# A change to a kernel

A Trainium2 kernel in raw Bass. Each change is traced through the code before it is run; then its result is given, and at the end why.

## The inputs

From the reference program:

~~~python
D_MODEL = 1024
BATCH = 1
SEQ = 256
DEPTH = 2
FOURIER_WIDTH = D_MODEL // 2
FOURIER_GROUPS = 4
CONV_WIDTH = D_MODEL // 2
CONV_KERNEL = 31
HEAD_DIM = 64
N_Q_HEADS = D_MODEL // HEAD_DIM
N_KV_HEADS = N_Q_HEADS // 4
WINDOW = 128
BLOCK = 128
ROPE_THETA = 10000.0
N_EXPERTS = 16
EXPERT_FF = D_MODEL
CAPACITY_FACTOR = 2
EPS = 1e-6
N_EVEN = (DEPTH + 1) // 2
N_ODD = DEPTH // 2
F32 = jnp.float32
D_FF = 2816
Q_BLOCK = 128
N_BRANCH = 3
SB_HEADS = 8
SB_HD = 64
MLA_HEADS = 8
MLA_NOPE = 64
MLA_ROPE = 32
MLA_V = 64
MLA_Q_LORA = 256
MLA_KV_LORA = 128
NSA_HEADS = 8
NSA_GROUPS = 2
NSA_REP = NSA_HEADS // NSA_GROUPS
NSA_HD = 64
CMP_LEN = 32
CMP_STRIDE = 16
CMP_HIDDEN = 128
SLC_LEN = 64
SLC_TOPK = 16
SLC_Q_CHUNK = 64
WIN = 512
FORCE_SCORE = 1e3
NEG_INF = -1e30
SB_W = SB_HEADS * SB_HD
NSA_KV_W = NSA_GROUPS * NSA_HD
N_IN = sum(IN_SIZES)
_drawn_inputs = setup_inputs
def setup_inputs(seed=0):
    out = dict(first_inputs(seed))
    for name, value in second_inputs(seed + 1).items():
        if name != "x":
            out[name + "_2"] = value
    return out
def setup_inputs(seed=0):
    import zlib
    import numpy as np
    out = dict(_drawn_inputs(seed))
    spreads = {}
    factors = {'mix_norm_g': 7.908,
     'ffn_norm_g': 4.654,
     'conv_b': 5.565,
     'conv_ln_g': 8.0,
     'conv_ln_b': 8.0,
     'attn_sink': 8.0,
     'router_b': 8.0,
     'mla_q_norm_2': 8.0,
     'mla_kv_norm_2': 5.108,
     'mla_qk_gain_q_2': 8.0,
     'mla_qk_gain_k_2': 8.0,
     'nsa_q_gain_2': 8.0,
     'nsa_k_gain_2': 8.0}
    for name, (base, spread) in spreads.items():
        noise = np.random.default_rng([zlib.crc32(name.encode()), seed]).standard_normal(out[name].shape)
        drawn = base * np.exp(spread * noise) if base else spread * noise
        out[name] = __import__('jax').numpy.asarray(drawn.astype(out[name].dtype))
    for name, factor in factors.items():
        out[name] = (out[name] * factor).astype(out[name].dtype)
    return out
~~~

## The kernel

This version passes the check below. Parts that the changes do not touch are left out, as marked.

~~~python
import math
import numpy as np
import concourse.bass as bass
from concourse import mybir
from concourse.alu_op_type import AluOpType as ALU
F32 = mybir.dt.float32
I32 = mybir.dt.int32
F32R = mybir.dt.float32r
ACT = mybir.ActivationFunctionType
AX = mybir.AxisListType
P = 128
S = 256
TT = S // P
D = 1024
KT = D // P
EPS = 1e-6
NEG = -1e30
N_EXP, CAP = 16, 32
GRP = P // CAP
N_GRP = N_EXP // GRP
D_FF = 2816
FT = D_FF // P
CONV_K, CONV_CH = 31, 512
PAD = CONV_K // 2
HD = 64
CMP_N = (S - 32) // 16 + 1
C_SBQ, C_SBK, C_SBV, C_CQ, C_CKV, C_KR = 0, 512, 1024, 1536, 1792, 1920
# ... lines 28 to 34 stand in the diff
    def __init__(self, trips, parent):
        self.trips, self.parent = trips, parent
        self.items, self.base, self.per, self.i = [], {}, {}, None
class Op:
    def __init__(self, engine, emit, waits, loop, lane=None):
        self.engine, self.emit, self.waits, self.loop = engine, emit, waits, loop
# ... lines 41 to 43 left out
        self.at = 0
class Prev:
    def __init__(self, op):
        self.op = op
class Queues:
# ... lines 49 to 51 left out
        self.top = Loop(1, None)
        self.cur = self.top
        self.last = {}
        self.pending = {}
        self.sems = {}
    def add(self, engine, emit, after=(), chain=False, lane=None):
        waits = [w for w in after if w is not None]
        if chain and self.last.get(engine):
            waits.append(self.last[engine])
        waits += self.pending.pop(engine, [])
        op = Op(engine, emit, waits, self.cur, lane)
# ... lines 63 to 66 left out
    def pe(self, emit, after=()):
        return self.add("pe", emit, after)
    def act(self, emit, after=(), chain=True):
        return self.add("act", emit, after, chain)
    def dve(self, emit, after=(), chain=True):
        return self.add("dve", emit, after, chain)
    def pool(self, emit, after=(), chain=True):
        return self.add("pool", emit, after, chain)
    def dma(self, lane, out, in_, after=(), engine="sp"):
        e = self.engines[engine]
        return self.add(engine, lambda: e.dma_start(out(), in_()), after, lane=lane)
    def fence(self):
        for e in ("pe", "act", "dve", "pool"):
            self.pending[e] = [op for n, op in self.last.items() if n != "sp"]
    def loop(self, trips):
        return _Body(self, trips)
    def finish(self):
        def mark(node):
            for it in node.items:
                if type(it) is Loop:
                    mark(it)
                else:
                    for w in it.waits:
# ... lines 90 to 104 left out
        for lane in self.top.per:
            self.sems[lane] = self.nc.alloc_semaphore("s_" + lane)
        for name in self.engines:
            self.put_out(name, self.top, {}, ())
    def value(self, w, active):
# ... lines 110 to 122 left out
        assert const >= 0, ("negative wait", op.lane, const)
        return const, terms
    def put_out(self, name, node, seen, active):
        eng = self.engines[name]
        for it in node.items:
# ... lines 128 to 137 left out
            for w in it.waits:
# ... lines 139 to 151 left out
            if it.signals:
                ins.then_inc(self.sems[it.lane], it.step)
# ... lines 154 to 169 left out
        self.freed = []
        self.held = False
        self.first = None
class Ring:
    def __init__(self, q, tensor):
        self.q = q
        self.slots = [Slot(tensor[:, n, :], f"w{n}") for n in range(N_SLOT)]
        self.n, self.limit = 0, N_SLOT
    def load(self, *pieces):
        while self.slots[self.n].held:
            self.n = (self.n + 1) % self.limit
        slot = self.slots[self.n]
        slot.held = True
        self.n = (self.n + 1) % self.limit
        after, tok = list(slot.freed), None
        for view, src in pieces:
            tok = self.q.dma(slot.lane, lambda view=view: view(slot.ap), src, after)
            if after is not None and self.q.cur is not self.q.top and slot.first is None:
                slot.first = tok
            after = []
        return slot, tok
    def free(self, slot, op):
        if op.engine == "pe":
            op.lane = "freed"
        slot.freed = [op]
        slot.held = False
# ... lines 196 to 199 left out
    def leave(self):
        assert self.n == self.start
        for s in self.slots:
            s.first.waits.append(Prev(s.freed[0]))
# ... lines 204 to 259 left out
COLS = [("c", 8), ("mix_norm_g", 16), ("ffn_norm_g", 16), ("ada_b", 96), ("conv_w", 124), ("conv_b", 4),
        ("conv_ln_g", 4), ("conv_ln_b", 4), ("ffn1_norm_2", 16), ("mix_norm_2", 16), ("ffn2_norm_2", 16),
        ("mla_q_norm_2", 4), ("mla_kv_norm_2", 2), ("cmp_pos_k_2", 64), ("cmp_pos_v_2", 64)]
ROWS = [("attn_sink", 16), ("router_b", 32), ("mla_qk_gain_q_2", 192), ("mla_qk_gain_k_2", 192),
        ("nsa_q_gain_2", 128), ("nsa_k_gain_2", 128)]
def _offsets(parts):
    out, at = {}, 0
# ... lines 267 to 286 left out
def build(nc, A, consts, n_col, n_row, dbg=None):
    q = Queues(nc)
    pe, act, dve, pool = q.pe, q.act, q.dve, q.pool
    T, V, C, G = nc.tensor, nc.vector, nc.scalar, nc.gpsimd
    def sb(name, *shape, dt=F32):
        return nc.alloc_sbuf_tensor(name, [P, *shape], dt)
    ring_at = -(-nc.sbuf_base // 32) * 32
    ring_sb = sb("ring", N_SLOT, SLOT)
# ... lines 295 to 303 stand in the diff
    off = {}
    at = 0
    for name, a in consts.items():
        off[name] = (at, a.shape[1])
        at += a.shape[1]
    const_sb = sb("const_sb", at)
    col_off, _ = _offsets(COLS)
    row_off, _ = _offsets(ROWS)
# ... lines 312 to 318 stand in the diff
    def K(name):
        a, n = off[name]
        return const_sb[:, a:a + n]
    def col(name, a=0, n=None):
        o, full = col_off[name]
        return col_sb[:, o + a:o + a + (n or full - a)]
    def row(name, a=0, n=None):
        o, full = row_off[name]
# ... lines 327 to 332 stand in the diff
        if len(shape) == 1:
            return v
        return v.rearrange(f"p ({' '.join(names)}) -> p {' '.join(names)}", **dict(zip(names, shape[:-1])))
    top, lent = [0], [0]
    def take(*shape, rounded=False):
        a, n = top[0], int(np.prod(shape))
        top[0] += n
        assert top[0] <= ARENA, ("arena", top[0])
        return shaped((arena_r if rounded else arena)[:, a:a + n], shape)
    def borrow(*shape, rounded=False):
# ... lines 343 to 347 left out
        flat = ring_sb[:, N_SLOT - LENT:, :].rearrange("p n c -> p (n c)")
        return shaped(flat[:, a:a + n], shape)
    ident = K("ident")
    def mm(out, lhsT, rhs, start, stop, after=(), **kw):
# ... lines 352 to 358 stand in the diff
    def ts(out, a, s1, s2=None, op0=ALU.mult, op1=None, after=(), **kw):
        if op1 is None:
            return dve(lambda: V.tensor_scalar(out, a, s1, None, op0), after, **kw)
        return dve(lambda: V.tensor_scalar(out, a, s1, s2, op0, op1), after, **kw)
    def stt(out, a, s, b, op0, op1, after=(), **kw):
        return dve(lambda: V.scalar_tensor_tensor(out, a, s, b, op0, op1), after, **kw)
    def cp(out, a, after=(), **kw):
        return dve(lambda: V.tensor_copy(out, a), after, **kw)
    def red(out, a, op, after=(), **kw):
        return dve(lambda: V.tensor_reduce(out, a, AX.X, op), after, **kw)
    def af(out, a, f, after=(), chain=True, **kw):
        return act(lambda: C.activation(out, a, f, **kw), after, chain)
    def wide(ap, n):
        return ap.unsqueeze(1).broadcast_to([ap.shape[0], n, ap.shape[1]])
    def deep(ap, n):
        return ap.unsqueeze(2).broadcast_to([ap.shape[0], ap.shape[1], n])
# ... lines 375 to 386 left out
    def normalise():
        ready = q.last["dve"]
        a = af(xn[:, 0, :], x[:, 0, :], ACT.Square, [ready], accum_out=stat[:, 0:1])
        dve(lambda: V.tensor_tensor_reduce(out=xn[:, 1, :], in0=x[:, 1, :], in1=x[:, 1, :], scale=1.0, scalar=0.0,
                                           op0=ALU.mult, op1=ALU.add, accum_out=stat[:, 1:2]))
        ts(stat[:, 2:4], stat[:, 0:2], 1.0 / D, EPS, ALU.mult, ALU.add, [a])
        af(stat[:, 2:4], stat[:, 2:4], ACT.Sqrt, [q.last["dve"]])
        r = dve(lambda: V.reciprocal(stat[:, 4:6], stat[:, 2:4]), [q.last["act"]])
        return [af(xn[:, 0, :], x[:, 0, :], ACT.Copy, [r], scale=stat[:, 4:5]),
                ts(xn[:, 1, :], x[:, 1, :], stat[:, 5:6])]
    def to_hT(done, scale, shift=None, parts=None, whole=True):
        src, dst = xn, hT
        freed = {}
# ... lines 400 to 424 left out
    def split(high, low, src, after=()):
        a = af(high, src, ACT.Copy, after, chain=False)
        return tt(low, src, high.bitcast(F32), ALU.subtract, [a], chain=False)
    def mm3(out, lhsT, rhs, start, stop, after=()):
        mm(out, lhsT[0], rhs[0], start, False, after)
        mm(out, lhsT[0], rhs[1], False, False)
        return mm(out, lhsT[1], rhs[0], False, stop)
    class Cut:
# ... lines 433 to 438 stand in the diff
            self.n += 1
# ... lines 440 to 465 stand in the diff
            b = banks[n % 2]
            for half in range(2):
                slot, tok = ring.load((lambda s: s.rearrange("p (k n) -> p k n", k=4),
                                       lambda w=w, n=n, half=half: w[half * 512:(half + 1) * 512, n * 512:(n + 1) * 512]
                                       .rearrange("(k p) n -> p k n", p=P)))
                for k in range(4):
                    m = mm(psum[32 * k:32 * k + 32, b, :], cond[:, half * 4 + k, :],
                           slot.ap[:, k * 512:(k + 1) * 512], half == 0, half == 1,
                           [tok, cond_ready, evac.get(b)], tile_position=(0, 32 * k))
                ring.free(slot, m)
                yield
            evac[b] = af(part[:, n, :], psum[:, b, :], ACT.Copy, [m], chain=False)
        done = q.last["act"]
        flat = part.rearrange("p a b -> p (a b)")
        bias = A["ada_b"][layer, which:which + 1]
# ... lines 481 to 489 stand in the diff
            half = slice(n * 512, (n + 1) * 512)
            mm(psum[:, banks[1], :], one, part[:, 4 + n, :], True, False, [q.last["act"]])
# ... lines 492 to 547 stand in the diff
        for t in range(TT):
            for k in range(KT):
                m = mm(psum[:, 0, t * 16:t * 16 + 16], hT[:, k, t * P:(t + 1) * P],
                       slot.ap[:, k * 16:(k + 1) * 16], k == 0, k == KT - 1, [tok])
        ring.free(slot, m)
        tt(aff, psum[:, 0, 0:32].rearrange("p (t e) -> p t e", t=TT), wide(row("router_b", layer * 16, 16), TT),
           ALU.add, [m])
# ... lines 555 to 566 stand in the diff
            a, b = bufs[r % 2], bufs[(r + 1) % 2]
            top8 = stat[0:N_EXP, 16 + 8 * r:24 + 8 * r]
            dve(lambda top8=top8, a=a: V.max(top8, a[0:N_EXP, :]))
# ... lines 570 to 572 left out
        dve(lambda: V.tensor_tensor_scan(slotT[0:N_EXP, :], work[0:N_EXP, :], work2[0:N_EXP, :], 0.0, ALU.add, ALU.add))
        tt(slotT[0:N_EXP, :], slotT[0:N_EXP, :], work[0:N_EXP, :], ALU.mult)
        ts(slotT[0:N_EXP, :], slotT[0:N_EXP, :], -1.0, op0=ALU.add)
# ... lines 576 to 591 stand in the diff
                freed[b] = af(out, src, ACT.Identity, [m, sel_ready], chain=False, scale=gain_col[:, k:k + 1],
                              bias=mods[1][:, k:k + 1])
            else:
# ... lines 595 to 604 stand in the diff
                m = tp(psum[:, 4 + g // 2, (g % 2) * S + t * P:(g % 2) * S + (t + 1) * P],
# ... lines 606 to 611 stand in the diff
        wg, wu, wd = A["moe_w_gate"], A["moe_w_up"], A["moe_w_down"]
        ring.enter()
        with q.loop(N_GRP) as L:
# ... lines 615 to 632 left out
            restage = cp(stage, xg[:, 1], [m_up], chain=False)
            restage.emit = lambda: V.tensor_copy(stage, xg[:, bass.ds(L.i + 1, 1)].rearrange("p a k c -> p (a k) c"))
            for n in range(2):
                a = af(gated[:, n * 512:(n + 1) * 512], psum[:, n, :], ACT.Silu, [m_gate])
                h = tt(hid[:, n * 512:(n + 1) * 512], psum[:, 2 + n, :], gated[:, n * 512:(n + 1) * 512], ALU.mult,
                       [a, m_up])
                for k in range(4 * n, 4 * n + 4):
# ... lines 640 to 647 stand in the diff
                if it.engine == "pe" and "pe" not in first:
# ... lines 649 to 666 stand in the diff
            pass
    def weave(background, steps, *streams):
# ... lines 669 to 678 left out
        bufs = [(room(4, S), room(2, 4, P), room(32)) for _ in range(2)]
# ... lines 680 to 764 left out
    def rope(dst1, dst2, s1, s2, cos, sin, t1, t2):
        tt(t1, s1, cos, ALU.mult)
        tt(t2, s2, sin, ALU.mult)
        tt(dst1, t1, t2, ALU.subtract)
# ... lines 769 to 782 stand in the diff
                for h in range(2)]
# ... lines 784 to 791 stand in the diff
        conv2 = take(4, S)
        sig = take(4, S)
        mid = take(4, 2, 2 * P)
        msq = take(S)
# ... lines 796 to 810 stand in the diff
            elif f < 8:
                freed[b] = cp(conv[:, f - 4, :], psum[:, b, 0:S], [m], chain=False)
# ... lines 813 to 850 left out
        done = q.last["dve"]
        for ch in range(4):
            a = af(conv[:, ch, :], conv2[:, ch, :], ACT.Silu, [done], scale=col("conv_ln_g", ch, 1),
                   bias=col("conv_ln_b", ch, 1), chain=False)
# ... lines 855 to 857 left out
        ring.take_back()
        add_gated([0, 1, 2, 3], m, 0)
        q.fence()
# ... lines 861 to 868 stand in the diff
        qT, kT, oT = take(8, S), take(4, S), take(8, S)
        mark = top[0]
        raw = take(TT, 1536)
# ... lines 872 to 882 left out
        for part in (c1, c2, c3):
            stt(ang, r, -part, ang, ALU.mult, ALU.add)
        ts(ang, ang, math.pi, -math.pi, ALU.min, ALU.max)
        af(sin, ang, ACT.Sin, [q.last["dve"]])
# ... lines 887 to 904 stand in the diff
        for t in range(TT):
            v4 = raw[:, t, 0:D].rearrange("p (h d) -> p h d", d=HD)
# ... lines 907 to 909 left out
            k4 = raw[:, t, D:D + 256].rearrange("p (h d) -> p h d", d=HD)
            rope(kdup[:, t, :, 0, 0:32], kdup[:, t, :, 0, 32:64], k4[:, :, 0:32], k4[:, :, 32:64],
                 wide(cos[:, t, :], 4), wide(sin[:, t, :], 4), t1[:, 0:4], t2[:, 0:4])
# ... lines 913 to 918 stand in the diff
                src = qr[:, t, k * P:(k + 1) * P] if k < 8 else kdup[:, t, k - 8].rearrange("p a d -> p (a d)")
                m = tp(psum[:, b, t * P:(t + 1) * P], src, [ready, fr[b] if k >= 4 else None])
# ... lines 921 to 926 left out
        top[0] = mark
# ... lines 928 to 947 left out
    def swiglu(layer, norm, wi, wo):
        top[0], lent[0] = 0, 0
        wi, wo = A[wi][layer], A[wo][layer]
        cut = Cut(borrow)
        hT_high = borrow(KT, S, rounded=True)
        silu, hid = borrow(S), borrow(2, S)
        hT_low = take(KT, S, rounded=True)
        hid_high, hid_low = take(FT, S, rounded=True), take(FT, S, rounded=True)
# ... lines 956 to 997 stand in the diff
        w = A["w_in_2"][layer]
        cut = Cut(take)
        hT_high, hT_low = take(KT, S, rounded=True), take(KT, S, rounded=True)
        top[0] = 0
        oT = take(3, 4, S)
# ... lines 1003 to 1009 left out
        merge = borrow(3, TT, D)
        low = borrow(TT, 416)
# ... lines 1012 to 1015 left out
        q.fence()
# ... lines 1017 to 1041 stand in the diff
            cut.read[buf] = m
# ... lines 1043 to 1056 stand in the diff
        slot, tok = ring.load(cols_chunk(w, C_GATE, 24))
        for t in range(TT):
            for k in range(KT):
# ... lines 1060 to 1341 left out
        top[0], lent[0] = mark_prep, mark_sb
# ... lines 1343 to 1360 left out
        top[0], lent[0] = mark_o, 3 * TT * D
        cut = Cut(take)
# ... lines 1363 to 1402 stand in the diff
        lent[0] = 3 * TT * D
        yT_high, yT_low = borrow(KT, S, rounded=True), borrow(KT, S, rounded=True)
        fr = {}
        for k in range(KT):
            b = 4 + k % 4
# ... lines 1408 to 1418 stand in the diff
            q.dma("dbg_" + name, lambda: dbg[name].rearrange("(t p) d -> p t d", p=P), lambda: x[:, :, :],
                  [q.last["dve"]])
            q.dve(lambda: V.memset(stat[:, 0:1], 0.0), [q.cur.items[-1]])
# ... lines 1422 to 1440 stand in the diff
    for t in range(TT):
        ring.free(slot, tt(x[:, t, :], xn[:, t, :], slot.ap[:, 0:D], ALU.mult, [tok, *done]))
# ... lines 1443 to 1445 left out
    for layer in range(2):
# ... lines 1447 to 1469 left out
    A = {}
    for n, a in arrays.items():
        A[n] = nc.dram_tensor("in_" + n, a.shape, mybir.dt.from_np(a.dtype), kind="ExternalInput").ap()
# ... lines 1473 to 1479 left out
    A = declare(nc, arrays)
# ... lines 1481 to 1483 left out
~~~

## The check

Each version is built for the chip and then run in the instruction-level simulator with its race detector on. The run must end, and the outputs must be finite and agree with the reference within bounds. A version can fail by a data race, a semaphore race, a deadlock, NaN or inf, wrong values, a read of memory that it has not written, or a refusal by the build. The simulator fills memory that was never written with NaN and refuses most reads of bytes that still belong to an earlier tile.

## Change 1, to the kernel above

~~~diff
--- before.py
+++ after.py
@@ -28,7 +28,7 @@
 C_NQ, C_CK, C_CV, C_SK, C_SV, C_WK, C_WV, C_GATE, C_MERGE = 1952, 2464, 2592, 2720, 2848, 2976, 3104, 3232, 3256
 SLOT = 2048
 N_SLOT = 12
-STEPS_A = (1, 1, 2)
+STEPS_A = (1, 1, 3)
 STEPS_B = (1, 1, 2)
 STEPS_C = 1
 class Loop:
@@ -295,9 +295,11 @@
     ring = Ring(q, ring_sb)
     x = sb("x", TT, D)
     xn = sb("xn", TT, D)
+    hT_at = -(-nc.sbuf_base // 32) * 32
     hT = sb("hT", KT, S)
     gates_b = [sb(f"gate_b{n}", D) for n in range(2)]
     mods = [sb(f"mod_cols{n}", 16) for n in range(2)]
+    mods_ahead = sb("mods_ahead", 24)
     gain_col = sb("gain_col", 8)
     cond = sb("cond", KT, 32)
     stat = sb("stat", 64)
@@ -312,7 +314,7 @@
     col_sb = sb("col_sb", n_col)
     row_sb = sb("row_sb", n_row)
     pos_i = sb("pos_i", TT, dt=I32)
-    ARENA = 15100
+    ARENA = 15076
     arena_at = -(-nc.sbuf_base // 32) * 32
     arena = sb("arena", ARENA)
     psum = nc.alloc_psum_tensor("psum", [P, 8, 512], F32)
@@ -327,6 +329,7 @@
         return row_sb[:, o + a:o + a + (n or full - a)]
     LENT = 6
     arena_r = nc.alloc_sbuf_tensor_at("arena_r", [P, ARENA], F32R, offset=arena_at)
+    hT_r = nc.alloc_sbuf_tensor_at("hT_r", [P, TT, D], F32R, offset=hT_at)
     lent_r = nc.alloc_sbuf_tensor_at("lent_r", [P, LENT * SLOT], F32R, offset=ring_at + (N_SLOT - LENT) * SLOT * 4)
     def shaped(v, shape):
         names = "abcd"[:len(shape)]
@@ -352,7 +355,6 @@
         return pe(lambda: T.matmul(out, lhsT, rhs, start=start, stop=stop, **kw), after)
     def tp(out, in_, after=()):
         k = in_.shape[0]
-        b = in_.start_partition if False else 0
         return pe(lambda: T.transpose(out, in_, ident[0:k, 0:k]), after)
     def tt(out, a, b, op, after=(), **kw):
         return dve(lambda: V.tensor_tensor(out, a, b, op), after, **kw)
@@ -433,6 +435,7 @@
         def __init__(self, room):
             self.bufs = [(room(SLOT, rounded=True), room(SLOT, rounded=True)) for _ in range(2)]
             self.read = [None, None]
+            self.ready = [None, None]
             self.n = 0
         def load(self, *pieces):
             b = self.n % 2
@@ -440,26 +443,47 @@
             slot, tok = ring.load(*pieces)
             done = split(*self.bufs[b], slot.ap, [tok, self.read[b]])
             ring.free(slot, done)
-            return b, done
+            self.ready[b] = [done, done]
+            return b
+        def load_half(self, *pieces):
+            slot, tok = ring.load(*pieces)
+            high, low = self.bufs[0]
+            half = slice(0, SLOT // 2)
+            self.ready[0] = [split(high[:, half], low[:, half], slot.ap[:, half], [tok])]
+            self.n, self.begun = 1, (slot, tok)
+        def other_half(self):
+            slot, tok = self.begun
+            high, low = self.bufs[0]
+            half = slice(SLOT // 2, SLOT)
+            done = split(high[:, half], low[:, half], slot.ap[:, half], [tok])
+            ring.free(slot, done)
+            self.ready[0].append(done)
+            return 0
         def part(self, b, at, n):
             return tuple(v[:, at:at + n] for v in self.bufs[b])
-    def in_turn(cut, pieces):
-        nxt = cut.load(*pieces[0])
+        def wait(self, b, at, n):
+            return self.ready[b][(at + n - 1) // (SLOT // 2)]
+    def in_turn(cut, pieces, begun=False):
+        nxt = cut.other_half() if begun else cut.load(*pieces[0])
         for n in range(len(pieces)):
             cur, nxt = nxt, cut.load(*pieces[n + 1]) if n + 1 < len(pieces) else None
             yield cur
+    def rows_piece_product(cut, buf, high, low, k0, kt, banks, after=()):
+        ks = (k0, k0 + 1)
+        order = [(k, b) for k in ks for b in range(4)] if k0 + 2 < kt else [(k, b) for b in range(4) for k in ks]
+        ms = {}
+        for k, b in order:
+            tok_t = slice(b // 2 * P, (b // 2 + 1) * P)
+            at = (k - k0) * D + (b % 2) * 512
+            ms[b] = mm3(psum[:, banks[b], :], (high[:, k, tok_t], low[:, k, tok_t]), cut.part(buf, at, 512),
+                        k == 0, k == kt - 1, [cut.wait(buf, at, 512), *after])
+        cut.read[buf] = ms[3]
+        return ms
     def rows_product(cut, pieces, high, low, banks, after=()):
-        last = 2 * len(pieces) - 1
-        for p2, (buf, ready) in enumerate(in_turn(cut, pieces)):
-            for k in (2 * p2, 2 * p2 + 1):
-                for t in range(TT):
-                    for n in range(2):
-                        tok_t = slice(t * P, (t + 1) * P)
-                        m = mm3(psum[:, banks[t * 2 + n], :], (high[:, k, tok_t], low[:, k, tok_t]),
-                                cut.part(buf, (k % 2) * D + n * 512, 512), k == 0, k == last, [ready, *after])
-            cut.read[buf] = m
-        return m
-    def modulation(layer, which, part, banks):
+        for n, buf in enumerate(in_turn(cut, pieces)):
+            ms = rows_piece_product(cut, buf, high, low, 2 * n, 2 * len(pieces), banks, after)
+        return ms
+    def modulation(layer, which, part, banks, keep=None):
         w = A["ada_w"][layer, which]
         evac = {}
         for n in range(6):
@@ -481,9 +505,17 @@
         slot, tok = ring.load((lambda s: s[0:1, 0:2 * D], lambda: bias[:, 0:2 * D]),
                               (lambda s: s[32:33, 0:D], lambda: bias[:, 2 * D:3 * D]))
         one = K("pick")
-        for k in range(16):
+        for k in range(24 if keep is not None else 16):
+            r = 32 * (k // 16)
             mm(psum[:, banks[0], k:k + 1], flat[:, k * P:(k + 1) * P], one[:, 0:1], True, False, [done])
-            m = mm(psum[:, banks[0], k:k + 1], slot.ap[0:1, k * P:(k + 1) * P], one[0:1, 0:1], False, True, [tok])
+            m = mm(psum[:, banks[0], k:k + 1], slot.ap[r:r + 1, (k % 16) * P:(k % 16 + 1) * P], one[r:r + 1, 0:1],
+                   False, True, [tok])
+            if k % 8 == 7:
+                yield
+        if keep is not None:
+            af(keep[:, :], psum[:, banks[0], 0:24], ACT.Copy, [m], chain=False)
+            ring.free(slot, m)
+            return
         af(mods[which][:, :], psum[:, banks[0], 0:16], ACT.Copy, [m], chain=False)
         yield
         for n in range(2):
@@ -492,56 +524,50 @@
             m = mm(psum[:, banks[1], :], one[32:33, :], slot.ap[32:33, half], False, True)
             af(gates_b[which][:, half], psum[:, banks[1], :], ACT.Copy, [m], chain=False)
         ring.free(slot, m)
-    def modulated(layer, which, norm_name, parts=None, whole=True):
-        stt(gain_col[:, :], mods[which][:, 8:16], 1.0, col(norm_name, layer * 8, 8), ALU.add, ALU.mult,
+    def spread(gate, columns, tmp, banks):
+        c = cp(tmp, deep(columns, P))
+        for k in range(KT):
+            m = mm(psum[:, banks[k // 4], (k % 4) * P:(k % 4 + 1) * P], tmp[:, k, :], ident, True, True, [c])
+        for n in range(2):
+            af(gate[:, n * 512:(n + 1) * 512], psum[:, banks[n], :], ACT.Copy, [m], chain=False)
+    def modulated(layer, which, norm_name, parts=None, first=None, mod_cols=None):
+        mod_cols = mods[which] if mod_cols is None else mod_cols
+        stt(gain_col[:, :], mod_cols[:, 8:16], 1.0, col(norm_name, layer * 8, 8), ALU.add, ALU.mult,
             [q.last["act"]])
-        return to_hT(normalise(), gain_col, mods[which], parts, whole)
-    def add_gated(banks, m, which):
+        done = normalise()
+        if first:
+            first()
+        return to_hT(done, gain_col, mod_cols, parts)
+    def add_gated(banks, ms, which):
         for t in range(TT):
             for n in range(2):
                 half = slice(n * 512, (n + 1) * 512)
-                tt(xn[:, t, half], psum[:, banks[t * 2 + n], :], gates_b[which][:, half], ALU.mult, [m], chain=False)
-        for t in range(TT):
+                r = tt(xn[:, t, half], psum[:, banks[t * 2 + n], :], gates_b[which][:, half], ALU.mult,
+                       [ms[t * 2 + n]], chain=False)
             tt(x[:, t, :], x[:, t, :], xn[:, t, :], ALU.add)
+        return r
     def rows_piece(w, k0, nk, width=D):
         return (lambda s: s[:, 0:nk * width].rearrange("p (k n) -> p k n", k=nk),
                 lambda: w[k0 * P:(k0 + nk) * P, :].rearrange("(k p) n -> p k n", p=P))
-    def rows_chunk(w, k0, nk):
-        return ring.load(rows_piece(w, k0, nk))
     def cols_chunk(w, c0, n, nk=KT, at=0):
         return (lambda s: s[:, at:at + nk * n].rearrange("p (k n) -> p k n", k=nk),
                 lambda: w[:, c0:c0 + n].rearrange("(k p) n -> p k n", p=P))
-    def project_rows(w, kt, lhsT, banks, after=()):
-        for k0 in range(0, kt, 2):
-            nk = min(2, kt - k0)
-            slot, tok = rows_chunk(w, k0, nk)
-            for k in range(k0, k0 + nk):
-                for t in range(TT):
-                    for n in range(2):
-                        m = mm(psum[:, banks[t * 2 + n], :], lhsT(k, t),
-                               slot.ap[:, (k - k0) * D + n * 512:(k - k0) * D + (n + 1) * 512],
-                               k == 0, k == kt - 1, [tok, *after])
-            ring.free(slot, m)
-        return m
-    def feature_major(slot, tok, width, c, bank_ap, src=None, kt=KT, after=(), at=0):
-        src = hT if src is None else src
-        for k in range(kt):
-            m = mm(bank_ap, slot.ap[:, at + k * width + c:at + k * width + c + P], src[:, k, :], k == 0, k == kt - 1,
-                   [tok, *after])
-        ring.free(slot, m)
-        return m
-    def experts(layer):
-        top[0] = 0
+    def experts(layer, background):
         xg = take(N_GRP + 1, KT, P)
+        y = take(D)
+        xn_high = shaped(arena_r[:, top[0]:top[0] + TT * D], (TT, D))
+        xn_low = hT_r[:, :, :]
         stage = take(KT, P)
         hid = take(D)
         hidT = take(KT, P)
         gated = hid
-        y = take(N_GRP, D)
-        slotT, work, work2, affT = (y[:, 0, n * S:(n + 1) * S] for n in range(4))
+        slotT, work, work2, affT = (y[:, n * S:(n + 1) * S] for n in range(4))
         aff = take(TT, N_EXP)
+        at = top[0]
         sel = take(TT, N_EXP, CAP)
-        ret = take(N_GRP, S)
+        sel_r = shaped(arena_r[:, at:top[0]], (TT, N_EXP, CAP))
+        ret = take(N_GRP + 1, S)
+        ret_now = take(S)
         slot_tok = take(TT, N_EXP)
         slot, tok = ring.load((lambda s: s[:, 0:KT * N_EXP].rearrange("p (k n) -> p k n", k=KT),
                                lambda: A["router_w"][layer].rearrange("(k p) n -> p k n", p=P)))
@@ -555,12 +581,17 @@
         red(stat[:, 8:10], aff, ALU.max)
         tt(aff, aff, deep(stat[:, 8:10], N_EXP), ALU.subtract)
         af(aff, aff, ACT.Exp, [q.last["dve"]])
+        for t in range(TT):
+            next(background, None)
+            xn_cut = split(xn_high[:, t, :], xn_low[:, t, :], xn[:, t, :])
         red(stat[:, 10:12], aff, ALU.add, [q.last["act"]])
         dve(lambda: V.reciprocal(stat[:, 12:14], stat[:, 10:12]))
         tt(aff, aff, deep(stat[:, 12:14], N_EXP), ALU.mult)
         for t in range(TT):
             m = tp(psum[0:N_EXP, 1, t * P:(t + 1) * P], aff[:, t, :], [q.last["dve"]])
         cp(affT[0:N_EXP, :], psum[0:N_EXP, 1, 0:S], [m])
+        for _ in range(8):
+            next(background, None)
         cp(work[0:N_EXP, :], affT[0:N_EXP, :])
         bufs = [work, work2]
         for r in range(CAP // 8):
@@ -576,16 +607,19 @@
         for t in range(TT):
             m = tp(psum[:, 2, t * 16:t * 16 + 16], slotT[0:N_EXP, t * P:(t + 1) * P], [q.last["dve"]])
         cp(slot_tok, psum[:, 2, 0:32].rearrange("p (t e) -> p t e", t=TT), [m])
+        for _ in range(2):
+            next(background, None)
         for t in range(TT):
-            tt(sel[:, t], deep(slot_tok[:, t, :], CAP), wide(K("iota"), N_EXP), ALU.is_equal)
+            tt(sel_r[:, t], deep(slot_tok[:, t, :], CAP), wide(K("iota"), N_EXP), ALU.is_equal)
         sel_ready = q.last["dve"]
-        flat = sel.rearrange("p t e c -> p t (e c)")
+        flat, flat_r = (v.rearrange("p t e c -> p t (e c)") for v in (sel, sel_r))
         freed = {}
         for k in range(KT):
             b = k % 4
             for t in range(TT):
-                m = mm(psum[:, b, :], xn[:, t, k * P:(k + 1) * P], flat[:, t, :], t == 0, t == TT - 1,
-                       [sel_ready, freed.get(b)])
+                mm(psum[:, b, :], xn_high[:, t, k * P:(k + 1) * P], flat_r[:, t, :], t == 0, False,
+                   [sel_ready, freed.get(b)])
+                m = mm(psum[:, b, :], xn_low[:, t, k * P:(k + 1) * P], flat_r[:, t, :], False, t == TT - 1)
             out = xg[:, 0:N_GRP, k, :]
             src = psum[:, b, :].rearrange("p (g c) -> p g c", g=N_GRP)
             if k % 2:
@@ -595,10 +629,10 @@
                 freed[b] = ts(out, src, gain_col[:, k:k + 1], mods[1][:, k:k + 1], ALU.mult, ALU.add, [m], chain=False)
         gathered = [q.last["act"], q.last["dve"]]
         pool(lambda: G.memset(xg[:, N_GRP], 0.0))
-        padded = q.last["pool"]
+        pool(lambda: G.memset(ret[:, N_GRP], 0.0))
         gathered_m = m
         for t in range(TT):
-            tt(sel[:, t], sel[:, t], deep(aff[:, t, :], CAP), ALU.mult, [gathered_m])
+            tt(sel[:, t], sel_r[:, t].bitcast(F32), deep(aff[:, t, :], CAP), ALU.mult, [gathered_m])
         sel_gated = q.last["dve"]
         for g in range(N_GRP):
             for t in range(TT):
@@ -606,6 +640,8 @@
                        flat[:, t, g * P:(g + 1) * P], [sel_gated])
         for h in range(2):
             cp(ret[:, 2 * h:2 * h + 2, :], psum[:, 4 + h, :].rearrange("p (g s) -> p g s", g=2), [m])
+        cp(ret_now, ret[:, 0, :])
+        run(background)
         cp(stage, xg[:, 0], gathered)
         q.fence()
         staged0 = q.last["dve"]
@@ -640,8 +676,13 @@
                     m = tp(psum[:, 4 + n, (k % 4) * P:(k % 4 + 1) * P], hid[:, k * P:(k + 1) * P], [h])
                 e = cp(hidT[:, 4 * n:4 * n + 4, :], psum[:, 4 + n, :].rearrange("p (k c) -> p k c", k=4), [m])
             m_down = matrix(wd, hidT, (6, 7), ad + [e])
-            e0 = act(lambda: C.activation(y[:, bass.ds(L.i, 1), 0:512].rearrange("p a n -> p (a n)"), psum[:, 6, :], ACT.Copy), [m_down])
-            e1 = dve(lambda: V.tensor_copy(y[:, bass.ds(L.i, 1), 512:D].rearrange("p a n -> p (a n)"), psum[:, 7, :]), [m_down])
+            e0 = af(y[:, 0:512], psum[:, 6, :], ACT.Copy, [m_down])
+            e1 = cp(y[:, 512:D], psum[:, 7, :], [m_down])
+            back = [mm(psum[:, b, :], ret_now[:, b // 2 * P:(b // 2 + 1) * P], y[:, (b % 2) * 512:(b % 2 + 1) * 512],
+                       True, True, [e0, e1]) for b in range(4)]
+            added = add_gated([0, 1, 2, 3], back, 1)
+            ret_next = cp(ret_now, ret[:, 1], [back[3]], chain=False)
+            ret_next.emit = lambda: V.tensor_copy(ret_now, ret[:, bass.ds(L.i + 1, 1)].rearrange("p a c -> p (a c)"))
             ag.append(0)
             first = {}
             for it in L.items:
@@ -649,18 +690,11 @@
                     first["pe"] = it
                 if it.engine == "act" and "act" not in first:
                     first["act"] = it
-            first["pe"].waits += [Prev(restage), Prev(h)]
+            first["pe"].waits += [Prev(ret_next)]
             first["act"].waits += [Prev(h)]
-            first_down = [it for it in L.items if it.engine == "pe"][-GRP * KT * 2]
+            first_down = [it for it in L.items if it.engine == "pe"][-GRP * KT * 2 - len(back)]
             first_down.waits += [Prev(e0), Prev(e1)]
-            a_first_hid = [it for it in L.items if it.engine == "dve"]
         ring.leave()
-        for t in range(TT):
-            for n in range(2):
-                for g in range(N_GRP):
-                    m = mm(psum[:, t * 2 + n, :], ret[:, g, t * P:(t + 1) * P], y[:, g, n * 512:(n + 1) * 512],
-                           g == 0, g == N_GRP - 1, [q.last["act"], q.last["dve"]])
-        add_gated([0, 1, 2, 3], m, 1)
         q.fence()
     def run(steps):
         for _ in steps:
@@ -769,14 +803,6 @@
         tt(t1, s2, cos, ALU.mult)
         tt(t2, s1, sin, ALU.mult)
         tt(dst2, t1, t2, ALU.add)
-    def token_major(slots, width, banks, after=()):
-        for s, (slot, tok) in enumerate(slots):
-            for k in range(4):
-                for t in range(TT):
-                    m = mm(psum[:, banks[t], 0:width], hT[:, s * 4 + k, t * P:(t + 1) * P],
-                           slot.ap[:, k * width:(k + 1) * width], s + k == 0, s * 4 + k == KT - 1, [tok, *after])
-            ring.free(slot, m)
-        return m
     def tm_slots(w, c0, width):
         return [ring.load((lambda s: s[:, 0:4 * width].rearrange("p (k n) -> p k n", k=4),
                            lambda h=h: w[h * 512:(h + 1) * 512, c0:c0 + width].rearrange("(k p) n -> p k n", p=P)))
@@ -784,8 +810,10 @@
     def fourier_conv(cut, parts):
         top[0] = 0
         high, low = parts
-        in_ready = [q.last["act"], q.last["dve"]]
         w = A["fc_w_in"][0]
+        tiles = [4, 5, 8, 9, 6, 7, 10, 11, 0, 1, 2, 3]
+        pieces = [[cols_chunk(w, f * P, 2 * P)] for f in tiles[::2]]
+        in_ready = modulated(0, 0, "mix_norm_g", parts, lambda: cut.load_half(*pieces[0]))
         uf = take(4, S)
         glu = take(4, S + 2 * PAD)
         conv = take(4, S)
@@ -796,15 +824,15 @@
         rstd = take(S)
         pool(lambda: G.memset(glu, 0.0))
         freed = {}
-        tiles = [4, 5, 8, 9, 6, 7, 10, 11, 0, 1, 2, 3]
-        weights = in_turn(cut, [[cols_chunk(w, f * P, 2 * P)] for f in tiles[::2]])
+        weights = in_turn(cut, pieces, begun=True)
         for n, f in enumerate(tiles):
             if n % 2 == 0:
-                buf, ready = next(weights)
+                buf = next(weights)
             b = n % 8
             for k in range(KT):
-                m = mm3(psum[:, b, 0:S], cut.part(buf, k * 2 * P + (n % 2) * P, P), (high[:, k, :], low[:, k, :]),
-                        k == 0, k == KT - 1, [ready, *in_ready, freed.get(b)])
+                at = k * 2 * P + (n % 2) * P
+                m = mm3(psum[:, b, 0:S], cut.part(buf, at, P), (high[:, k, :], low[:, k, :]),
+                        k == 0, k == KT - 1, [cut.wait(buf, at, P), *in_ready, freed.get(b)])
             cut.read[buf] = m
             if f < 4:
                 freed[b] = af(uf[:, f, :], psum[:, b, 0:S], ACT.Copy, [m], chain=False)
@@ -861,8 +889,11 @@
     def windowed(cut, parts):
         top[0] = 0
         high, low = parts
-        in_ready = [q.last["act"], q.last["dve"]]
         w = A["attn_w_qkv"][0]
+        pieces = [[(lambda s: s.rearrange("p (k n) -> p k n", k=4),
+                    lambda n=n, h=h: w[h * 512:(h + 1) * 512, n * 512:(n + 1) * 512]
+                    .rearrange("(k p) n -> p k n", p=P))] for n in range(3) for h in range(2)]
+        in_ready = modulated(1, 0, "mix_norm_g", parts, lambda: cut.load_half(*pieces[0]), mods_ahead)
         ang, r, cos, sin = take(TT, 32), take(TT, 32), take(TT, 32), take(TT, 32)
         kdup = take(TT, 4, 2, HD)
         v = take(TT, 4 * HD)
@@ -887,18 +918,16 @@
         stt(r, ang, -1.0, ang, ALU.mult, ALU.max)
         ts(r, r, -1.0, math.pi / 2, ALU.mult, ALU.add)
         af(cos, r, ACT.Sin, [q.last["dve"]])
-        weights = in_turn(cut, [[(lambda s: s.rearrange("p (k n) -> p k n", k=4),
-                                  lambda n=n, h=h: w[h * 512:(h + 1) * 512, n * 512:(n + 1) * 512]
-                                  .rearrange("(k p) n -> p k n", p=P))] for n in range(3) for h in range(2)])
+        weights = in_turn(cut, pieces, begun=True)
         for n in range(3):
             b = [2 * n, 2 * n + 1]
             for h in range(2):
-                buf, ready = next(weights)
+                buf = next(weights)
                 for k in range(4):
                     for t in range(TT):
                         kk, tok_t = 4 * h + k, slice(t * P, (t + 1) * P)
                         m = mm3(psum[:, b[t], :], (high[:, kk, tok_t], low[:, kk, tok_t]), cut.part(buf, k * 512, 512),
-                                kk == 0, kk == KT - 1, [ready, *in_ready])
+                                kk == 0, kk == KT - 1, [cut.wait(buf, k * 512, 512), *in_ready])
                 cut.read[buf] = m
             for t in range(TT):
                 cp(raw[:, t, n * 512:(n + 1) * 512], psum[:, b[t], :], [m, q.last["act"]], chain=False)
@@ -913,6 +942,7 @@
             cp(kdup[:, t, :, 1, :], kdup[:, t, :, 0, :])
             cp(v[:, t, :], raw[:, t, 1280:1536])
         ready = q.last["dve"]
+        spread(gates_b[0], mods_ahead[:, 16:24], raw[:, 0, 0:D].rearrange("p (k n) -> p k n", k=KT), [6, 7])
         for k in range(12):
             b = k % 4
             for t in range(TT):
@@ -956,42 +986,34 @@
         q.fence()
         def up(f):
             half = KT * P
-            return cut.load(cols_chunk(wi, f * P, P), cols_chunk(wi, D_FF + f * P, P, at=half))
-        nxt = up(0)
+            return cols_chunk(wi, f * P, P), cols_chunk(wi, D_FF + f * P, P, at=half)
         done = normalise()
+        cut.load_half(*up(0))
         in_ready = to_hT(done, col(norm, layer * 8, 8), parts=(hT_high, hT_low), whole=False)
+        nxt = cut.other_half()
         moving = lambda k: (hT_high[:, k, :], hT_low[:, k, :])
         bank_free, hid_read = {}, {}
         for f in range(FT):
-            buf, ready = nxt
-            if f + 1 < FT:
-                nxt = up(f + 1)
-            else:
-                nxt = cut.load(rows_piece(wo, 0, 2))
+            buf = nxt
+            nxt = cut.load(*(up(f + 1) if f + 1 < FT else [rows_piece(wo, 0, 2)]))
             b = 4 + f % 4
             for part in range(2):
                 for k in range(KT):
-                    m = mm3(psum[:, b, part * S:(part + 1) * S], cut.part(buf, part * KT * P + k * P, P), moving(k),
-                            k == 0, k == KT - 1, [ready, *in_ready, bank_free.get(b)])
+                    at = (part * KT + k) * P
+                    m = mm3(psum[:, b, part * S:(part + 1) * S], cut.part(buf, at, P), moving(k),
+                            k == 0, k == KT - 1, [cut.wait(buf, at, P), *in_ready, bank_free.get(b)])
             cut.read[buf] = m
             a = af(silu, psum[:, b, 0:S], ACT.Silu, [m, q.last["dve"]])
             bank_free[b] = h = tt(hid[:, f % 2, :], psum[:, b, S:2 * S], silu, ALU.mult, [a, hid_read.get(f % 2)])
             hid_read[f % 2] = last = split(hid_high[:, f, :], hid_low[:, f, :], hid[:, f % 2, :], [h])
         for k0 in range(0, FT, 2):
-            buf, ready = nxt
+            buf = nxt
             if k0 + 2 < FT:
                 nxt = cut.load(rows_piece(wo, k0 + 2, 2))
-            for k in range(k0, k0 + 2):
-                for t in range(TT):
-                    for n in range(2):
-                        tok_t = slice(t * P, (t + 1) * P)
-                        m = mm3(psum[:, t * 2 + n, :], (hid_high[:, k, tok_t], hid_low[:, k, tok_t]),
-                                cut.part(buf, (k - k0) * D + n * 512, 512), k == 0, k == FT - 1, [ready, last])
-            cut.read[buf] = m
-        for t in range(TT):
-            for n in range(2):
-                xs = x[:, t, n * 512:(n + 1) * 512]
-                stt(xs, psum[:, t * 2 + n, :], 0.5, xs, ALU.mult, ALU.add, [m], chain=False)
+            ms = rows_piece_product(cut, buf, hid_high, hid_low, k0, FT, [0, 1, 2, 3], [last])
+        for b in range(4):
+            xs = x[:, b // 2, (b % 2) * 512:(b % 2 + 1) * 512]
+            stt(xs, psum[:, b, :], 0.5, xs, ALU.mult, ALU.add, [ms[b]], chain=False)
         q.fence()
     def mixer(layer):
         top[0], lent[0] = 0, 0
@@ -1017,25 +1039,25 @@
         feature = [(C_SBQ, lambda f: sqT[:, f, :], HD ** -0.5), (C_SBQ + 256, lambda f: sqT[:, 2 + f, :], HD ** -0.5),
                    (C_SBK, lambda f: skT[:, f, :], 1.0), (C_SBK + 256, lambda f: skT[:, 2 + f, :], 1.0),
                    (C_CK, lambda f: (ckT, cvT)[f], 1.0)]
-        halves_of = lambda c0, n: [(c0, n, h) for h in range(2)]
         token = [(C_SBV, 512, lambda t: sv[:, t, :]), (C_CQ, 416, lambda t: low[:, t, :])]
-        loads = [(lambda c0=c0: cut.load(cols_chunk(w, c0, 2 * P))) for c0, _, _ in feature]
-        loads += [(lambda c0=c0, n=n, h=h: cut.load(
-            (lambda s: s[:, 0:4 * n].rearrange("p (k n) -> p k n", k=4),
-             lambda: w[h * 512:(h + 1) * 512, c0:c0 + n].rearrange("(k p) n -> p k n", p=P))))
-            for c0, n, _ in token for h in range(2)]
-        nxt = loads.pop(0)()
-        in_ready = to_hT(normalise(), col("mix_norm_2", layer * 8, 8), parts=(hT_high, hT_low))
+        pieces = [[cols_chunk(w, c0, 2 * P)] for c0, _, _ in feature]
+        pieces += [[(lambda s, n=n: s[:, 0:4 * n].rearrange("p (k n) -> p k n", k=4),
+                     lambda c0=c0, n=n, h=h: w[h * 512:(h + 1) * 512, c0:c0 + n].rearrange("(k p) n -> p k n", p=P))]
+                   for c0, n, _ in token for h in range(2)]
+        done = normalise()
+        cut.load_half(*pieces[0])
+        in_ready = to_hT(done, col("mix_norm_2", layer * 8, 8), parts=(hT_high, hT_low))
+        weights = in_turn(cut, pieces, begun=True)
         bank_free = {}
         n = 0
         for c0, dst, sc in feature:
-            buf, ready = nxt
-            nxt = loads.pop(0)()
+            buf = next(weights)
             for f in range(2):
                 b = 4 + n % 4
                 for k in range(KT):
-                    m = mm3(psum[:, b, 0:S], cut.part(buf, k * 2 * P + f * P, P), (hT_high[:, k, :], hT_low[:, k, :]),
-                            k == 0, k == KT - 1, [ready, *in_ready, bank_free.get(b)])
+                    at = (k * 2 + f) * P
+                    m = mm3(psum[:, b, 0:S], cut.part(buf, at, P), (hT_high[:, k, :], hT_low[:, k, :]),
+                            k == 0, k == KT - 1, [cut.wait(buf, at, P), *in_ready, bank_free.get(b)])
                 bank_free[b] = (af(dst(f), psum[:, b, 0:S], ACT.Copy, [m], chain=False, scale=sc) if n % 2 else
                                 ts(dst(f), psum[:, b, 0:S], sc, after=[m], chain=False))
                 n += 1
@@ -1043,14 +1065,13 @@
         for c0, width, dst in token:
             banks = (0, 1) if c0 == C_SBV else (2, 3)
             for h in range(2):
-                buf, ready = nxt
-                if loads:
-                    nxt = loads.pop(0)()
+                buf = next(weights)
                 for k in range(4):
                     for t in range(TT):
                         tok_t = slice(t * P, (t + 1) * P)
                         m = mm3(psum[:, banks[t], 0:width], (hT_high[:, 4 * h + k, tok_t], hT_low[:, 4 * h + k, tok_t]),
-                                cut.part(buf, k * width, width), h + k == 0, h * 4 + k == KT - 1, [ready, *in_ready])
+                                cut.part(buf, k * width, width), h + k == 0, h * 4 + k == KT - 1,
+                                [cut.wait(buf, k * width, width), *in_ready])
                 cut.read[buf] = m
             cp(dst(0), psum[:, banks[0], 0:width], [m], chain=False)
             af(dst(1), psum[:, banks[1], 0:width], ACT.Copy, [m], chain=False)
@@ -1363,40 +1384,30 @@
         y = take(TT, D)
         prod = take(2, 512)
         oT_high, oT_low = borrow(3, 4, S, rounded=True), borrow(3, 4, S, rounded=True)
+        pieces = [[rows_piece(A[n][layer], k0, 2)] for n in ("proj_sb_2", "proj_mla_2", "proj_nsa_2") for k0 in (0, 2)]
+        pieces += [[rows_piece(A["w_out_2"][layer], k0, 2)] for k0 in range(0, KT, 2)]
+        cut.load_half(*pieces[0])
+        o_ready, opened = [split(oT_high[:, 0], oT_low[:, 0], oT[:, 0])], []
+        weights = in_turn(cut, pieces, begun=True)
         for br in range(3):
-            o_ready = split(oT_high[:, br], oT_low[:, br], oT[:, br])
-            if br == 0:
-                pieces = [rows_piece(A[n][layer], k0, 2) for n in ("proj_sb_2", "proj_mla_2", "proj_nsa_2") for k0 in (0, 2)]
-                pieces += [rows_piece(A["w_out_2"][layer], k0, 2) for k0 in range(0, KT, 2)]
-                nxt = cut.load(pieces.pop(0))
+            if br:
+                o_ready.append(split(oT_high[:, br], oT_low[:, br], oT[:, br]))
         for br in range(3):
-            opened = af(merge[:, br], merge[:, br], ACT.Sigmoid)
-        def rows3(high, low, kt, banks, after):
-            nonlocal nxt
-            for k0 in range(0, kt, 2):
-                buf, ready = nxt
-                if pieces:
-                    nxt = cut.load(pieces.pop(0))
-                for k in range(k0, k0 + 2):
-                    for t in range(TT):
-                        for n in range(2):
-                            tok_t = slice(t * P, (t + 1) * P)
-                            m = mm3(psum[:, banks[t * 2 + n], :], (high[:, k, tok_t], low[:, k, tok_t]),
-                                    cut.part(buf, (k - k0) * D + n * 512, 512), k == 0, k == kt - 1, [ready, *after])
-                cut.read[buf] = m
-            return m
+            opened.append(af(merge[:, br], merge[:, br], ACT.Sigmoid, chain=False))
         read = {}
         for br in range(3):
             banks = [[0, 1, 2, 3], [4, 5, 6, 7]][br % 2]
-            m = rows3(oT_high[:, br], oT_low[:, br], 4, banks, [o_ready, read.get(br - 2)])
-            for n in range(2):
-                for t in range(TT):
+            for k0 in (0, 2):
+                ms = rows_piece_product(cut, next(weights), oT_high[:, br], oT_low[:, br], k0, 4, banks,
+                                        [o_ready[br], read.get(br - 2)])
+            for t in range(TT):
+                for n in range(2):
                     ys, half = y[:, t, n * 512:(n + 1) * 512], slice(n * 512, (n + 1) * 512)
-                    src = psum[:, banks[t * 2 + n], :]
+                    src, m = psum[:, banks[t * 2 + n], :], ms[t * 2 + n]
                     if br == 0:
-                        tt(ys, merge[:, br, t, half], src, ALU.mult, [opened, m], chain=False)
+                        tt(ys, merge[:, br, t, half], src, ALU.mult, [opened[br], m], chain=False)
                     else:
-                        tt(prod[:, t, :], merge[:, br, t, half], src, ALU.mult, [m])
+                        tt(prod[:, t, :], merge[:, br, t, half], src, ALU.mult, [opened[br], m])
                         tt(ys, ys, prod[:, t, :], ALU.add)
             read[br] = q.last["dve"]
         q.fence()
@@ -1408,11 +1419,12 @@
             for t in range(TT):
                 m = tp(psum[:, b, t * P:(t + 1) * P], y[:, t, k * P:(k + 1) * P], [fr.get(b)])
             fr[b] = split(yT_high[:, k, :], yT_low[:, k, :], psum[:, b, 0:S], [m])
-        m = rows3(yT_high, yT_low, KT, [0, 1, 2, 3], [q.last["dve"]])
-        for t in range(TT):
-            for n in range(2):
-                xs = x[:, t, n * 512:(n + 1) * 512]
-                tt(xs, psum[:, t * 2 + n, :], xs, ALU.add, [m], chain=False)
+        y_ready = q.last["dve"]
+        for k0 in range(0, KT, 2):
+            ms = rows_piece_product(cut, next(weights), yT_high, yT_low, k0, KT, [0, 1, 2, 3], [y_ready])
+        for b in range(4):
+            xs = x[:, b // 2, (b % 2) * 512:(b % 2 + 1) * 512]
+            tt(xs, psum[:, b, :], xs, ALU.add, [ms[b]], chain=False)
         q.fence()
     def probe(name):
         if dbg and name in dbg:
@@ -1422,19 +1434,20 @@
     q.fence()
     for layer in range(2):
         top[0] = 0
-        run(modulation(layer, 0, take(6, 512), [0, 1]))
-        q.fence()
+        if layer == 0:
+            run(modulation(0, 0, take(6, 512), [0, 1]))
+            q.fence()
         ring.lend(LENT)
         lent[0] = 0
         cut = Cut(borrow)
         parts = (borrow(KT, S, rounded=True), borrow(KT, S, rounded=True))
-        modulated(layer, 0, "mix_norm_g", parts)
         (fourier_conv if layer == 0 else windowed)(cut, parts)
         probe(f"mix{layer}")
         top[0] = 0
         modulated(layer, 1, "ffn_norm_g")
         q.fence()
-        experts(layer)
+        ahead = modulation(1, 0, take(6, 512), [6, 7], mods_ahead) if layer == 0 else iter(())
+        experts(layer, ahead)
         probe(f"moe{layer}")
     done = normalise()
     slot, tok = ring.load((lambda s: s[:, 0:D], lambda: A["final_norm_g"].partition_broadcast(P)))
~~~

### Trace

1. The diff, in order.
- STEPS_A (1,1,3): weave pacing only.
- New `hT_r`, an F32R alias [P,2,1024] over `hT`; `mods_ahead` has 24 floats; ARENA shrinks by 24.
- `Cut`: `ready`, `load_half`, `other_half`, `wait`; `rows_piece_product` returns one matmul per bank.
- `modulation`: `keep`, 24 columns, bias row from partition 32, yields at k=7, 15, 23.
- `spread` is new (gate via `ident`); `modulated` gains `first`; `add_gated` waits per bank and returns `r`.
- `experts`: new arena layout, `xn_high`/`xn_low`, `sel_r`, `ret_now`, `background` steps, `back` matmuls on banks 0-3 inside the loop, changed `Prev` waits.
- `fourier_conv`, `windowed`, `swiglu`, `mixer`: half loads and per-bank waits.
- Main loop: layer 1's modulation runs in the background of layer 0's experts, on banks 6 and 7.

2. Space. SBUF gains 24 floats and ARENA loses 24, so the total is unchanged. Arena in experts: part 3072 + xg 5120 + y 1024 + stage 1024 + hid 1024 + hidT 1024 + aff 32 + sel 1024 + ret 1280 + ret_now 256 + slot_tok 32 = 14912 ≤ 15076. `experts` no longer sets `top[0] = 0`, but main does so before `take(6, 512)`. Some of the sizes in the other phases are left out.

3. Aliases. `xn_high` covers 2048 floats from top, that is `stage` and `hid`. Do they collide? The last reader is the gather matmul just before `m` on PE; `cp(stage, xg[:, 0], gathered)` waits on evacuations that waited for `m`. `hid` is written after the fence. Both are ordered. `xn_low` overwrites `hT`, which the router matmuls read. The DVE subtract follows `tt(aff, psum..., [m])` on DVE, and it waits for the ACT copy, which follows Exp, which waited for DVE. It is ordered. The next `to_hT` rewrites `hT` after a fence.

4. `split` in experts. ACT writes `xn_high` after Exp, whose chain passed the router matmuls, so `xn` is complete. `red(stat[:, 10:12], aff, ..., [q.last["act"]])` now names the second copy; ACT is FIFO, so Exp completes before it. Gather matmuls wait on `sel_ready`, a chained DVE op later than both subtracts, which themselves waited for the copies. `xn_cut` is unused, yet covered.

5. F32R operands. `xn_high`, `xn_low` and `sel_r` are all written under F32R names before the matmul reads them, and both operands are F32R. Then `tt(sel[:, t], sel_r[:, t].bitcast(F32), ...)` writes the F32 name for t=0 and t=1 before the transposes read `flat`. The values 0 and 1 are exact. hi·sel + lo·sel restores nearly full precision. No read under an unwritten name is found.

6. Background stepping. The modulation has 12 half-yields. Explicit `next` calls number 2+8+2 = 12; `run(background)` does the rest. Banks alternate 6, 7, with `evac.get(b)` guarding reuse. Experts use banks 0-5 before the loop. `evac[b]` for n is issued at the following `next`. For n=5 that is inside `run`, and `done = q.last["act"]` is that copy. The column matmuls to bank 6 wait on `done`, after evac n=4 in ACT order. `gathered` is captured before `run`, when the last ACT op is the k=7 evacuation.
The evacuation copies are ACT ops with `chain=False`, and they change `q.last["act"]`. After the first `next`, no ACT op is added; after the second `next` (half 1 of n=0) the yield also precedes the evacuation. Step 4 stands.

7. Column groups. Each k starts with start=True in bank 6, clearing bits only; the Trainium skill, PSUM, states that data stays. Each group ends before the next. For k=16..23: `flat[:, k*128]` reaches 3072, which is 6·512. `slot.ap[32:33, (k%16)*P]` holds the third bias block, loaded over 0:D. `one[32:33, 0:1]` shares partition 32 with it, as the existing gate matmul needs `one[32:33, :]` to be ones. `tok` is the last DMA on the lane, which counts both pieces. `ring.free(slot, m)` gives `m` the lane "freed" after `af` listed it; values are resolved at `finish`. The fence before the loop uses `last["pe"]` = that `m`.

8. Loop, banks 0-3. Trip i: the gate and up matmuls write banks 0-3; Silu reads 0,1; `h` reads 2,3. `back` waits on `e0`, `e1`, which wait on `m_down`, which waits on `e`, after both `h` (chained), each after its Silu. Ordered. `add_gated` reads the banks on DVE, then `ret_next`, last on DVE. Next trip: `first["pe"].waits += [Prev(ret_next)]`. DVE is strict FIFO, so `restage`, `h` and the bank reads precede it. This replaces the removed `Prev(restage)`, `Prev(h)`.

9. `y` across trips. `e0`/`e1` of trip i+1 overwrite `y`, which `back` of trip i read. They wait on `m_down` of trip i+1, later on PE; the Trainium skill, TensorE page, states matmuls end in program order. Before trip 0, `y` held slotT and work, behind the fence. `first_down` at index -64-4: GRP·KT·2 = 64 down matmuls plus 4 `back`, correct. `Prev(e0)`, `Prev(e1)` guard banks 6, 7.

10. `ret_next` at trip 3 reads `ret[:, 4]`, memset on Pool before the fence, which includes Pool's last op. `ret_now` is rewritten only after `back[3]`. In `add_gated`, `xn` writes with `chain=False` in trip i+1 follow the `x += xn` read of trip i: they wait on `back`, which follows `Prev(ret_next)`. Is `ret_next` ordered after the last add? It has `chain=False` and waits only on `back[3]`. The order rests on DVE FIFO alone; within `add_gated` no read-after-write is unchained: each `tt(x...)` is chained to the preceding write. The `x` read in trip i+1 is chained to an op behind the PE wait on `ret_next`, which completed after the add. Summing gate·partial per group is linear.

11. `add_gated([0,1,2,3], m, 0)` in `fourier_conv` is unchanged and now indexes `ms[...]`. `m` comes from left-out lines; `project_rows` was deleted as unused, and `rows_product` now returns the dict. The lines are left out.

12. `load_half`. It omits `self.read`; each use is on a fresh Cut. `swiglu` and `mixer` call it after `q.fence()`; the mixer tail follows left-out lines. `wait`: (at+n-1)//1024 picks the half holding the last element. Width 416 only occurs on full loads. For piece 0 with rows: at=512, n=512 gives 0; at=1024 gives 1. `other_half` frees the slot after the later DVE op. `in_turn` with `begun` loads piece 1 into buffer 1, since n=1.

13. Per-bank order. Last piece: b-major, `ms[3]` last; `stop` at k=kt-1 per bank. A reader of bank b runs while PE writes bank b+1, a different bank. FT=22, k0=20 is last.

14. `spread`. `cp(tmp, ...)` overwrites `raw[:, 0, 0:D]` after the chained rope reads. out[m,n] = tmp[n,k,m] = column k at partition n, the right gate. Banks 6, 7 are unused by the qkv groups (0-5). The following transposes use banks 0-3. Do the attention stage's uses of banks 6, 7 or of `raw`'s bytes wait for the copies? Those lines are left out. `windowed`'s `hT` parts follow a fence.

15. Mixer tail. Sigmoids with `chain=False` touch disjoint `merge` parts and are waited on by `opened[br]`. In the t-outer order, `prod[:, t]` reuse is chained. `y_ready` is captured once.

16. Weighing. No printed line shows a fault. The riskiest new access is the rewrite of banks 0-3 by the next trip, closed by `first["pe"].waits += [Prev(ret_next)]`. Residual risk lies in the alias of `hT` and in unchained DVE pairs. The forecast is a pass.

Verdict before the run: it passes the check (chance of passing: 62 in 100).

### Result

The version failed with a data race.

~~~text
PsumBankConflict: PSUM bank conflict (core 0): PE WRITE(psum) and the earlier PE WRITE(psum) both use PSUM bank 6, partitions 0-31, and nothing orders them: the earlier instruction is PE instruction #756 and engine PE is only synchronized with PE instructions through #716. PSUM collision: two Tensor Engine matmuls from different row tiles (stationary operands at SBUF partitions 0 and 32, tiling mode 32x128) write the same PSUM bank quadrant (partitions 0-127 and 0-127) without ordering. The PE array runs different row tiles of one tiling mode concurrently; on trn2 this is NRT error 1004 (PSUM_COLLISION) at 4 or more fp32 columns per matmul and silently wrong sums at 1-2 columns.
Prior Instruction I-914 :  PE Matmult out=[dt.float32@psum_set+3087:[[4096, 128], [1, 1]]] in=[dt.float32@const_sb_set+3072:[[3776, 1], [1, 1]], dt.float32@ring_set+3968:[[24576, 1], [1, 128]]] start_tensor_calc=False stop_tensor_calc=True tile_size=(32, 128) tile_position=(0, 0) 
Current Instruction I-916 :  PE Matmult out=[dt.float32@psum_set+3088:[[4096, 128], [1, 1]]] in=[dt.float32@const_sb_set+123904:[[3776, 1], [1, 1]], dt.float32@ring_set+788480:[[24576, 1], [1, 128]]] start_tensor_calc=False stop_tensor_calc=True tile_size=(32, 128) tile_position=(32, 0) 
~~~

## Trying a fix

The message names two PE matmuls writing bank 6: `psum+3087` is column 15 (3072 + 15) and `psum+3088` column 16. In `modulation`, `r = 32 * (k // 16)` takes the bias row and `one` from partition 0 at k=15 and from partition 32 at k=16. These are row tiles (0, 0) and (32, 0) of one 32x128 mode. The K=128 matmul between them adds no wait; PE is synchronized only through #716, while the earlier writer is #756. Disjoint columns and queue order do not suffice. The widened `range(24 if keep is not None else 16)` with its `r` line set this off. Different banks, or a completion wait or an explicit drain between them, would cure this pair of tiles. The printed gate path already puts partition 32 in `banks[1]`; columns 16-23 can do likewise, with a copy from each bank.

~~~diff
--- before.py
+++ after.py
@@ -508,11 +508,13 @@
         for k in range(24 if keep is not None else 16):
             r = 32 * (k // 16)
-            mm(psum[:, banks[0], k:k + 1], flat[:, k * P:(k + 1) * P], one[:, 0:1], True, False, [done])
-            m = mm(psum[:, banks[0], k:k + 1], slot.ap[r:r + 1, (k % 16) * P:(k % 16 + 1) * P], one[r:r + 1, 0:1],
+            b = banks[k // 16]
+            mm(psum[:, b, k:k + 1], flat[:, k * P:(k + 1) * P], one[:, 0:1], True, False, [done])
+            m = mm(psum[:, b, k:k + 1], slot.ap[r:r + 1, (k % 16) * P:(k % 16 + 1) * P], one[r:r + 1, 0:1],
                    False, True, [tok])
             if k % 8 == 7:
                 yield
         if keep is not None:
-            af(keep[:, :], psum[:, banks[0], 0:24], ACT.Copy, [m], chain=False)
+            af(keep[:, 0:16], psum[:, banks[0], 0:16], ACT.Copy, [m], chain=False)
+            af(keep[:, 16:24], psum[:, banks[1], 16:24], ACT.Copy, [m], chain=False)
             ring.free(slot, m)
             return
~~~

Bank 6 now receives only the partition-0 bias tile and bank 7 only the partition-32 one. `done` is the n=5 evacuation of bank 7, so its reuse is ordered, and both copies wait on the last PE write. No space is added, and `keep` is still filled with 24 columns before the fence. The main risk is a fault that this early stop hid, in the loop's `Prev` waits, the F32R aliases or left-out callers such as the `add_gated` call with `m`. Chance of passing: 76 in 100.

The patched version passed the check.

The pass bears out the cause: with columns 16-23 in `banks[1]`, no other fault shows in the simulator; the patched version was not run on a chip. The patch cures the fault and adds no wait between the tiles. It gives up the single evacuation copy for two.

## Why change 1 failed

The rule comes from the Trainium skill, PSUM page: different row tiles must not access one bank at once, and software must synchronise them. Before the change, `range(16)` kept each bias row of `banks[0]` at partition 0, and only the gate matmuls took partition 32, in `banks[1]`.

The trace in hindsight. Step 7 visited the lines and closed them wrongly. It said "Each group ends before the next" and accepted the new operand because "`one[32:33, 0:1]` shares partition 32 with it, as the existing gate matmul needs `one[32:33, :]` to be ones". It checked data, indices and written-bits, but not the row tile against the output's bank. The gate matmul used as precedent writes `banks[1]`, so it gave no cover. Step 16's "No printed line shows a fault" is false for the same reason: the `r` line and the single `banks[0]` are both printed. It ranked the loop's banks 0-3 as riskiest.

Step 6 holds: the evacuation for n=0 is issued only at the third `next`, and the second `next` precedes the second `split`, so `q.last["act"]` at `red` is the second copy. The arena sum 14912 in step 2 recounts correctly.

To carry over. When a change moves the start partition of a small-K matmul's operands (here from 0 to 32) or the bank that it writes, list the other small-K matmuls that write the same PSUM bank and quadrant. Different row tiles of one tiling mode that write one bank and quadrant need a wait or an explicit drain between them, unless they are moved to separate banks or onto one row tile; program order on PE is not enough.
